# A change to a kernel

A Trainium2 kernel in raw Bass. Each change is traced through the code before it is run; then its result is given, and at the end why.

## The inputs

From the reference program:

~~~python
D_MODEL = 1024
BATCH = 1
SEQ = 256
DEPTH = 2
N_MIXERS = 2
PLE_DIM = 256
FFN_HIDDEN = ((8 * D_MODEL // 3 + 255) // 256) * 256
DA_HEADS = 8
DA_HEAD_DIM = D_MODEL // (2 * DA_HEADS)
Q_BLOCK = 128
NA_HEADS = 16
NA_HEAD_DIM = D_MODEL // NA_HEADS
GRID_W = 64
NA_KR = 8
NA_KC = 16
NORM_EPS = 1e-6
SUBLN_EPS = 1e-5
DEPTH_2 = 1
N_META = 16
D_MIX = D_MODEL
HEAD_DIM = 64
D_ATTN = D_MIX // 2
N_ATTN_HEADS = D_ATTN // HEAD_DIM
D_CONV = D_MIX - D_ATTN
N_CONV_GROUPS = D_CONV // HEAD_DIM
CONV_WIDTH = 3
D_FF = 4 * D_MODEL
EPS = 1e-5
NEG_INF = -1e30
D_IN_PROJ = 3 * D_ATTN + N_ATTN_HEADS + 3 * D_CONV
_drawn_inputs = setup_inputs
def setup_inputs(seed=0):
    out = dict(first_inputs(seed))
    for name, value in second_inputs(seed + 1).items():
        if name != "x":
            out[name + "_2"] = value
    return out
def setup_inputs(seed=0):
    import zlib
    import numpy as np
    out = dict(_drawn_inputs(seed))
    spreads = {}
    factors = {'norm_ple': 4.416,
     'da_lambda_k1': 8.0,
     'da_lambda_q2': 8.0,
     'out_norm_g_2': 3.834,
     'norm_mlp_g_2': 3.586,
     'final_norm_g_2': 2.697}
    for name, (base, spread) in spreads.items():
        noise = np.random.default_rng([zlib.crc32(name.encode()), seed]).standard_normal(out[name].shape)
        drawn = base * np.exp(spread * noise) if base else spread * noise
        out[name] = __import__('jax').numpy.asarray(drawn.astype(out[name].dtype))
    for name, factor in factors.items():
        out[name] = (out[name] * factor).astype(out[name].dtype)
    return out
~~~

## The kernel

This version passes the check below. Parts that the changes do not touch are left out, as marked.

~~~python
import math
from contextlib import ExitStack
import concourse.bass as bass
from concourse import mybir
ALU = mybir.AluOpType
ACT = mybir.ActivationFunctionType
F32 = mybir.dt.float32
F32R = mybir.dt.float32r
I32 = mybir.dt.int32
AX_X = mybir.AxisListType.X
P = 128
D = 1024
S = 256
TB = S // P
META = 16
T = META + S
KD = D // P
X0 = 64
XP = X0 + S
UNIT = 2048
# ... lines 21 to 26 stand in the diff
EPS_HEAD = 1e-5
EPS_2 = 1e-5
HEAD_SCALE = 0.125
MASKED = -1e30
GRID = 64
KR, KC = 8, 16
NEAR = 384
RUN = 5 * 31 + 64
class Order:
    def __init__(self, sem, keys):
        self.sem = sem
        self.place = {k: n + 1 for n, k in enumerate(keys)}
        assert len(self.place) == len(keys)
    def nth(self, *key):
        return self.place[key]
def two_blocks_kernel(nc, t, out):
    ctx = ExitStack()
    with ctx:
        def sb(name, shape, dt=F32):
            return ctx.enter_context(nc.sbuf_tensor(name, shape, dt))
        def sem(name):
            return ctx.enter_context(nc.semaphore(name))
        units = []
# ... lines 50 to 62 left out
        PARTS = [("q", 0), ("k", 0), ("v", 0), ("k", 1), ("v", 1), ("q", 2), ("k", 2), ("v", 2), ("q", 3), ("k", 3), ("v", 3)]
        first = {}
# ... lines 65 to 98 left out
        for kh in range(2):
# ... lines 100 to 113 left out
        wh = sb("wh", [P, RING, UNIT], F32R)
        wl = sb("wl", [P, RING, UNIT], F32R)
        h = sb("h", [P, TB, D])
        hn = sb("hn", [P, TB, D])
        xh = sb("xh", [P, KD, XP], F32R)
        xl = sb("xl", [P, KD, XP], F32R)
# ... lines 120 to 130 left out
        ident = sb("ident", [P, P])
        ones = sb("ones", [P, P])
        stat = sb("stat", [P, 48])
        rstd = sb("rstd", [P, 24])
# ... lines 135 to 139 left out
        r_cols = sb("r_cols", [P, T])
# ... lines 141 to 146 left out
        lam = sb("lam", [P, 4])
        gain_rows = sb("gain_rows", [KD, P])
        gain_cols = sb("gain_cols", [P, KD])
# ... lines 150 to 158 left out
        bank = [ctx.enter_context(nc.psum_tensor(f"bank{i}", [P, 512], F32)) for i in range(8)]
# ... lines 160 to 163 left out
        near = b_reg[:, :].rearrange("p (h m) -> p h m", h=16)
# ... lines 165 to 168 left out
        lams = pt[:, 0, 0:256].rearrange("p (v d) -> p v d", v=4)
        lam_out = pt[:, 0, 256:320]
        sub_col = sb("sub_col", [P, 1])
        dist_i = b_reg[:, 8 * NEAR:9 * NEAR].bitcast(I32)
        dist_f = b_reg[:, 9 * NEAR:10 * NEAR]
        dist_n = b_reg[:, 10 * NEAR:11 * NEAR]
        meta_gain = v_reg[0:META, 0:D]
# ... lines 176 to 197 left out
        wf_h = ah[:, :].rearrange("p (k m) -> p k m", k=KD)
        wf_l = al[:, :].rearrange("p (k m) -> p k m", k=KD)
        meta_s = k_reg[0:META, 0:D]
        meta_n = k_reg[0:META, D:2 * D]
        def tok(b):
            return slice(X0 + b * P, X0 + (b + 1) * P)
        NORMS = ["mix0", "ffn0", "ple0", "mix1", "ffn1", "ple1", "fin1", "mix2", "ffn2", "fin2"]
        BC = [(b, c) for b in range(2) for c in range(2)]
# ... lines 206 to 212 stand in the diff
                TURNS += [(f"ple{l}", *k) for k in CB]
        SQ, NRM = [], []
        for n in NORMS:
# ... lines 216 to 218 left out
            elif n != "mix2":
                SQ += [(n, *k) for k in (BC if n == "mix0" else CB)]
                NRM += [(n, *k) for k in (CB if n in LATER + ["fin2"] else BC)] if n != "mix0" else []
            if n == "mix0":
                SQ.append(("meta", 0, 0))
                NRM.append(("meta", 0, 0))
        ATT = [(l, i) for l in range(3) for i in range(16)]
        ITS = [(l, j, b) for l in range(3) for j in range(ffn_shape[l][0]) for b in range(2)]
        s_raw = [sem(f"raw_landed{i}") for i in range(RAW)]
        s_hi = sem("unit_hi")
        s_lo = sem("unit_lo")
        s_used = sem("unit_used")
        sumsq = Order(sem("sumsq"), SQ)
# ... lines 232 to 241 stand in the diff
        q_ready = Order(sem("q_ready"), [(l, c) for l in range(2) for c in (0, 2, 3)])
        q_scaled = Order(sem("q_scaled"), [(1, 0), (1, 2), (1, 3), (2, 0), (2, 1)])
        diag_ready = Order(sem("diag_ready"), [("mix0",), ("mix1",), ("mix2",)])
        r_spread = Order(sem("r_spread"), [("mix0",), ("mix1",), ("mix2",)])
        r_ready = Order(sem("r_ready"), [("mix0",), ("mix1",), ("mix2",)])
# ... lines 247 to 282 left out
        a_hi = Order(sem("a_hi"), ITS)
        a_lo = Order(sem("a_lo"), ITS)
        s_dve = sem("dve_own")
# ... lines 286 to 294 stand in the diff
        s_meta = sem("meta_landed")
        s_small = sem("small_landed")
        s_lamv = sem("lambda_landed")
        s_emb = sem("emb_landed")
        s_bv = sem("bias_v_landed")
        s_rpb = sem("rpb_landed")
        s_late = sem("late_landed")
# ... lines 302 to 307 stand in the diff
        s_fdone = sem("f_product_done")
        s_fabs = sem("f_abs_ready")
        s_fe = sem("f_exp_ready")
# ... lines 311 to 332 left out
        s_store = sem("stored")
        def used(eng, u):
            eng.wait_ge(s_used, u + 1)
# ... lines 336 to 348 stand in the diff
        def up_bank(j, b):
            return bank[2 * b] if j == 0 else bank[4 + b]
        def pp_bank(b, n):
# ... lines 352 to 373 left out
        def _(sp):
            def load_x(c):
                cols = slice(512 * c, 512 * c + 512)
                for b in range(TB):
                    sp.dma_start(h[:, b, cols], t["x"][0].rearrange("(b p) n -> p b n", p=P)[:, b, cols]).then_inc(s_x[c], 16)
            load_x(0)
            for i in range(NU):
                if i >= RAW:
# ... lines 382 to 390 stand in the diff
                for c0, c1, src in units[i]:
                    sp.dma_start(dst[:, :, c0:c1], src).then_inc(s_raw[i % RAW], 16)
            for c in range(2):
                for b in range(TB):
                    sp.wait_ge(s_final[b], c + 1)
                    cols = slice(512 * c, 512 * c + 512)
                    sp.dma_start(out[0].rearrange("(b p) n -> p b n", p=P)[:, b, cols], hn[:, b, cols]).then_inc(s_store, 16)
            sp.wait_ge(s_store, 16 * 2 * TB)
# ... lines 399 to 405 stand in the diff
            own = [0]
            def link(ins):
                own[0] += 1
                ins.then_inc(s_pool, 1)
                pool.wait_ge(s_pool, own[0])
# ... lines 411 to 413 left out
            def load_gain(n):
                if n >= 3:
                    wait(pool, normed, NORMS[n - 2], 1, 1)
                pool.dma_start(gains[:, n % 2, :], gain_of[n].partition_broadcast(P)).then_inc(s_gain[n % 2], 16)
            link(nc.gpsimd.memset(ident[:, :], 0.0))
            nc.gpsimd.affine_select(out=ident[:, :], in_=ident[:, :], compare_op=ALU.not_equal, fill=1.0, base=0,
                                    pattern=[[-1, P]], channel_multiplier=1).then_inc(s_ident, 1)
            nc.gpsimd.iota(dist_i, pattern=[[-1, NEAR]], base=P, channel_multiplier=1).then_inc(s_dist, 1)
            pool.dma_start(meta_s, t["meta_tokens_2"]).then_inc(s_meta, 16)
            pool.dma_start(meta_gain, t["norm_mix_g_2"][0].partition_broadcast(META)).then_inc(s_meta, 16)
# ... lines 424 to 430 stand in the diff
            with nc.allow_non_contiguous_dma("biases and convolution weights, a few KB"):
                pool.dma_start(sub_col[:, :], t["da_subln"][0].rearrange("(p o) -> p o", o=1)).then_inc(s_small, 16)
                pool.dma_start(bias_q[:, :], t["na_b_qkv"][0, 0:2 * D].rearrange("(g p) -> p g", p=P)).then_inc(s_small, 16)
# ... lines 434 to 437 left out
                for at in (0, 64):
                    pool.dma_start(bf[at:at + 8, :], t["b_f_2"].rearrange("a h -> h a")).then_inc(s_small, 16)
# ... lines 440 to 455 left out
            for r in range(2):
                for c in range(GRID):
                    src = bass.AP(tensor=rpb.tensor, offset=(5 - r) * 31 + KC - 1 - c, ap=[[15 * 31, 16], [1, RUN]])
                    row = GRID * r + c
                    pool.dma_start(runs[row:row + 1, :].rearrange("p (h x) -> p h x", h=16),
                                   src.unsqueeze(0)).then_inc(s_rpb, 16)
# ... lines 462 to 519 left out
        def _(act):
            own = [0]
            split = [0]
            def link(ins):
                own[0] += 1
                ins.then_inc(s_act, 1)
                act.wait_ge(s_act, own[0])
            def split_to(n):
                while split[0] < min(n, NU):
                    i = split[0]
                    act.wait_ge(s_raw[i % RAW], landed[i])
                    if i >= RING:
                        used(act, i - RING)
                    nc.scalar.activation(wh[:, i % RING, :], raw[:, i % RAW, :], ACT.Copy).then_inc(s_hi, 1)
                    split[0] += 1
            def square(name, b, c, junk, src=h):
                i = 4 * NORMS.index(name) + 2 * b + c
                nc.scalar.activation(junk, src[:, b, 512 * c:512 * c + 512], ACT.Square, scale=D ** -0.5,
                                     accum_out=stat[:, i:i + 1]).then_inc(sumsq.sem, 1)
# ... lines 539 to 544 left out
            def turn_hi(name, b, c):
                wait(act, turned, name, b, c)
                if name == "att0":
                    act.wait_ge(s_small, 16 * 9)
                nc.scalar.activation(xh[:, 4 * c:4 * c + 4, tok(b)],
                                     turn_bank(name, b, c)[:, :].rearrange("p (k s) -> p k s", k=4),
                                     ACT.Copy, scale=sub_col[:, 0:1] if name == "att0" else 1.0).then_inc(turned_hi.sem, 1)
# ... lines 552 to 600 stand in the diff
                g, b = s // 2, s % 2
                wait(act, shifted, l, s)
                if l < 2:
                    for m in range(2):
                        ins = nc.scalar.activation(prob[:, s % 3, 256 * m:256 * m + 256], prob[:, s % 3, 256 * m:256 * m + 256],
                                                   ACT.Exp, scale=-1.0, bias=row_neg[:, s % 3, m:m + 1],
                                                   accum_out=row_sum[:, b, 2 * g + m:2 * g + m + 1])
                    ins.then_inc(exped.sem, 1)
                else:
                    n = META + P * (b + 1)
                    nc.scalar.activation(prob_2(s, n), prob_2(s, n), ACT.Exp, scale=-1.0,
                                         bias=row_neg[:, s % 4, 0:1],
                                         accum_out=row_sum[:, b, g:g + 1]).then_inc(exped.sem, 1)
            def copy_turned(l, i):
# ... lines 615 to 620 left out
                nc.scalar.activation(pt[:, i % 2, 0:n], bank[6][:, 0:n], ACT.Copy).then_inc(p_copied.sem, 1)
            def attention_step(l, s):
# ... lines 623 to 629 left out
                if l == 0 and 0 <= e < 16 and e % 4 == 3:
                    g = e // 4
                    wait(act, valued, 0, e)
                    nc.scalar.activation(hn[:, :, 256 * g:256 * g + 256],
                                         bank[7][:, :].rearrange("p (b n) -> p b n", b=TB), ACT.Copy).then_inc(o_out0.sem, 1)
# ... lines 635 to 639 left out
                    for b in range(TB):
                        for m in range(2):
                            at, col = P * (2 * b + m), 4 * b + 2 * (g % 2) + m
# ... lines 643 to 651 stand in the diff
                for j in range(n_it):
                    u = first["up", l, j]
# ... lines 654 to 657 left out
                    for b in range(TB):
# ... lines 659 to 664 left out
                        if l < 2:
                            ins = nc.scalar.activation(e_s[:, b, 0:256], up_bank(j, b)[:, 0:256], ACT.Tanh,
                                                       scale=r_half[:, LATER.index(name), b:b + 1])
# ... lines 668 to 671 left out
                    for b in range(TB):
                        wait(act, a_turned, l, j, b)
                        nc.scalar.activation(ah[:, 0:256 * kt].rearrange("p (k s) -> p k s", s=S)[:, :, b * P:(b + 1) * P],
                                             bank[6 + b][:, 0:kt * P].rearrange("p (k s) -> p k s", s=P),
                                             ACT.Copy).then_inc(a_hi.sem, 1)
                split_to(first["down", l, n_it - 1] + dn + 3)
            for l in range(LAYERS):
# ... lines 679 to 686 left out
                def head_norms(c, b):
                    wait(act, head_root, c)
                    for m in range(4):
                        dst = hn[:, b, 512 * c + P * m:512 * c + P * (m + 1)]
                        at = 8 * c + 4 * b + m
                        ins = nc.scalar.activation(dst, dst, ACT.Copy, scale=hst[:, at:at + 1])
                    ins.then_inc(heads0.sem, 1)
                def v_copy(c):
                    used(act, first["v", 0, c])
                    cols = slice(256 * c, 256 * c + 256)
                    for b in range(TB):
                        ins = nc.scalar.activation(v_s[:, b, cols], part_bank("v", c)[:, S * b:S * b + S], ACT.Copy,
                                                   scale=rstd[:, b:b + 1])
# ... lines 700 to 706 stand in the diff
                nc.scalar.activation(ah[:, 512:1024], bank[6][:, :], ACT.Copy).then_inc(emb_hi.sem, 1)
                if l == 0:
                    wait(act, turned, "meta", 0, 0)
                    nc.scalar.activation(xh[:, :, X0 - META:X0], bank[7][:, 0:P].rearrange("p (k s) -> p k s", k=KD),
                                         ACT.Copy).then_inc(turned_hi.sem, 1)
# ... lines 712 to 747 left out
                wait(act, sumsq, f"ffn{l}", 1, 1)
# ... lines 749 to 753 left out
                for n in range(2):
# ... lines 755 to 759 left out
                    for b in range(TB):
# ... lines 761 to 769 left out
                        nc.scalar.activation(prob[:, b, :], bank[2 * b + 1 if n == 0 else 4 + b][:, :], ACT.Tanh,
                                             scale=r_half[:, LATER.index(name), b:b + 1]).then_inc(gate_e.sem, 1)
# ... lines 772 to 828 left out
            for i in range(2):
                act.wait_ge(s_ynormed, i + 1)
                nc.scalar.activation(xh[:, 4 + 2 * i:6 + 2 * i, X0:XP], y_s[:, 2 * i:2 * i + 2, :],
                                     ACT.Copy).then_inc(turned_hi.sem, 1)
# ... lines 833 to 839 left out
            for c in range(2):
                cols = slice(512 * c, 512 * c + 512)
                wait(act, normed, "fin2", 1, c)
                nc.scalar.activation(hn[:, 1, cols], hn[:, 1, cols], ACT.Copy,
                                     scale=rstd[:, 19:20]).then_inc(s_final[1], 1)
        @block.tensor
        def _(pe):
            def unit(u):
                pe.wait_ge(s_lo, split_count(u))
                return wh[:, u % RING, :], wl[:, u % RING, :]
# ... lines 850 to 854 left out
            def x_of(k, cols):
                return xh[:, k, cols], xl[:, k, cols]
# ... lines 857 to 867 stand in the diff
                wait(pe, normed, name, b, c)
                turn(name, b, c)
# ... lines 870 to 872 left out
            def tokens_unit(u, kh, banks, name, first_kh, last_kh, cols=(tok(0), tok(1)), signal=None, fine=False):
                w_hi, w_lo = (w.rearrange("p (k n) -> p k n", k=4) for w in unit(u))
# ... lines 875 to 887 left out
            def features_unit(u, kh, dst, shared, cols, name, fine=False, free=None, signal=None):
                w_hi, w_lo = (w.rearrange("p (k n) -> p k n", k=4) for w in unit(u))
                for b in range(TB):
                    need(name, b, kh)
                for m in range(4):
# ... lines 893 to 901 left out
                    elif signal and kh == 1:
                        ins.then_inc(signal, 1)
                    if fine or m % 2 == 1:
                        yield
            def first_unit(steps, name, spots):
# ... lines 907 to 925 stand in the diff
                    pass
            def spread_root(name, dst):
                wait(pe, diag_ready, name)
                pe.wait_ge(s_ident, 3)
                nc.tensor.matmul(dst[:, 0:S], ones[:, :], diag, start=True, stop=True).then_inc(r_spread.sem, 1)
            def pair(first_bank):
                return lambda m: bank[first_bank + m // 2][:, 256 * (m % 2):256 * (m % 2) + 256]
# ... lines 933 to 1008 left out
            def feed_forward(l):
# ... lines 1010 to 1027 left out
                for j in range(1, n_it + 1):
# ... lines 1029 to 1037 left out
                    for d in range(dn):
                        w_hi, w_lo = (w.rearrange("p (k n) -> p k n", k=2) for w in unit(first["down", l, j - 1] + d))
# ... lines 1040 to 1056 left out
            def meta_turn():
                wait(pe, normed, "meta", 0, 0)
                for k in range(KD):
                    ins = nc.tensor.transpose(bank[7][:, META * k:META * k + META], meta_n[:, k * P:(k + 1) * P],
                                              ident[0:META, 0:META])
                ins.then_inc(turned.sem, 1)
            pe.wait_ge(s_ident, 1)
            for l in range(LAYERS):
# ... lines 1065 to 1082 stand in the diff
                    dst = part_bank(part, c)
                    at = PARTS.index((part, c))
# ... lines 1085 to 1096 stand in the diff
                            else:
                                ins = three(dst[:, half], (w_hi[:, k, i * P:(i + 1) * P], w_lo[:, k, i * P:(i + 1) * P]),
                                            x_of(k, x_cols), i == 0 and k == 0, k == KD - 1)
                        if i == 1:
                            ins.then_inc(s_used, 1)
                        yield
                u = first["q", l, 0]
                if l == 0:
                    first_pair(x_cols)
# ... lines 1106 to 1113 stand in the diff
                for b in range(TB):
                    for k in range(2):
                        ins = nc.tensor.transpose(bank[6][:, S * k + b * P:S * k + (b + 1) * P],
                                                  p_s[:, b, k * P:(k + 1) * P], ident[:, :])
# ... lines 1118 to 1148 left out
                run(tokens_unit(first["wo", l] + 2, 1, (bank[0], bank[2]), f"att{l}", 0, 1, signal=summed.sem))
                last = tokens_unit(first["wo", l] + 3, 1, (bank[1], bank[3]), f"att{l}", 0, 1, signal=summed.sem)
# ... lines 1151 to 1155 left out
                w_hi, w_lo = (w.rearrange("p (k n) -> p k n", k=2) for w in unit(first["pp", l]))
# ... lines 1157 to 1255 left out
        def _(dve):
            own = [0]
            split = [0]
            def link(ins):
                own[0] += 1
                ins.then_inc(s_dve, 1)
                dve.wait_ge(s_dve, own[0])
            def split_to(n):
                while split[0] < min(n, NU):
                    i = split[0]
                    dve.wait_ge(s_hi, split_count(i))
                    nc.vector.tensor_tensor(wl[:, i % RING, :], raw[:, i % RAW, :],
                                            wh[:, i % RING, :].bitcast(F32), ALU.subtract).then_inc(s_lo, 1)
                    split[0] += 1
            def inv_root(y, x, signal=None):
                rows, n = x.shape
                m, t_ = root_m[0:rows, 0:n], root_t[0:rows, 0:n]
                nc.vector.tensor_scalar(m, x, -0.5, None, ALU.mult)
                link(nc.vector.tensor_scalar(y.bitcast(I32), x.bitcast(I32), -0.5, float(0x5F3759DF), ALU.mult, ALU.add))
                for step in range(3):
                    if n == 1:
                        link(nc.vector.scalar_tensor_tensor(out=t_, in0=y, scalar=m, in1=y, op0=ALU.mult, op1=ALU.mult))
                    else:
                        link(nc.vector.tensor_tensor(t_, y, y, ALU.mult))
                        link(nc.vector.tensor_tensor(t_, t_, m, ALU.mult))
                    ins = nc.vector.scalar_tensor_tensor(out=y, in0=t_, scalar=1.5, in1=y, op0=ALU.add, op1=ALU.mult)
                    if signal and step == 2:
                        ins.then_inc(signal, 1)
                    else:
                        link(ins)
            def gain_there(i):
                dve.wait_ge(s_gain[i % 2], 16 * ((i + 1) // 2))
            def row_roots(name, eps, signal=None):
                i = NORMS.index(name)
                wait(dve, sumsq, name, 1, 1)
                parts = stat[:, 4 * i:4 * i + 4].rearrange("p (b c) -> p b c", b=TB)
                link(nc.vector.scalar_tensor_tensor(out=root_x[:, 0:2], in0=parts[:, :, 0], scalar=eps, in1=parts[:, :, 1],
                                                    op0=ALU.add, op1=ALU.add))
                r_ = rstd[:, 2 * i:2 * i + 2]
                inv_root(r_, root_x[:, 0:2], signal)
                return r_
# ... lines 1297 to 1309 left out
            def diagonal(name, r_):
                for b in range(TB):
                    ins = nc.vector.tensor_scalar(diag[:, b * P:(b + 1) * P], ident[:, :], r_[:, b:b + 1], None, ALU.mult)
                ins.then_inc(diag_ready.sem, 1)
# ... lines 1314 to 1400 left out
            def head_sums(g):
                wait(dve, head_sq, 2, g)
                for b in range(TB):
                    at = 8 * b + 4 * g
# ... lines 1405 to 1430 left out
            def feed_forward(l):
# ... lines 1432 to 1434 left out
                for j in range(n_it):
# ... lines 1436 to 1453 left out
                    for b in range(TB):
                        wait(dve, a_hi, l, j, b)
                        v = (slice(None), slice(None), slice(b * P, (b + 1) * P))
                        nc.vector.tensor_tensor(al[:, 0:256 * kt].rearrange("p (k s) -> p k s", s=S)[v],
                                                bank[6 + b][:, 0:kt * P].rearrange("p (k s) -> p k s", s=P),
                                                ah[:, 0:256 * kt].bitcast(F32).rearrange("p (k s) -> p k s", s=S)[v],
                                                ALU.subtract).then_inc(a_lo.sem, 1)
                u = first["down", l, n_it - 1] + dn
                split_to(u + 3)
                def done(n, b):
                    if (n, b) == (1, 1):
                        used(dve, u - 1)
# ... lines 1466 to 1528 stand in the diff
                                                   r_cols[:, META:T].unsqueeze(1).to_broadcast([P, 2, S]), ALU.mult)
                def q_over_rms(c):
                    used(dve, first["q", l, c] + (1 if c == 0 else 0))
                    wait(dve, r_ready, f"mix{l}")
                    for i in range(2 if c == 0 else 1):
                        src = bank[i] if c == 0 else part_bank("q", c)
                        g = 2 * c + 2 * i
                        if l == 1:
                            ins = over_rms(q_t, g, src)
                        else:
                            ins = nc.vector.scalar_tensor_tensor(out=q_t[:, g:g + 2, :],
                                                                 in0=src[:, :].rearrange("p (g s) -> p g s", g=2),
                                                                 scalar=HEAD_SCALE,
                                                                 in1=r_cols[:, META:T].unsqueeze(1).to_broadcast([P, 2, S]),
                                                                 op0=ALU.mult, op1=ALU.mult)
                    ins.then_inc((q_ready if l == 0 else q_scaled).sem, 1)
                def k_out(c):
                    used(dve, first["k", l, c])
                    ins = over_rms(k_t, 2 * c, part_bank("k", c))
                    if l == 1:
                        link(ins)
                        for m in range(2 * c, 2 * c + 2):
                            ins = nc.vector.tensor_scalar(k_t[:, m, :], k_t[:, m, :], bias_q[:, 8 + m:9 + m], None, ALU.add)
                    ins.then_inc(k_ready.sem, 1)
                def v_out(c):
# ... lines 1554 to 1557 left out
                    src = part_bank("v", c)[:, :].rearrange("p (b n) -> p b n", b=TB)
                    dve.wait_ge(s_bv, 16)
                    for b in range(TB):
                        at = 2 * NORMS.index("mix1") + b
                        ins = nc.vector.scalar_tensor_tensor(out=v_s[:, b, cols], in0=src[:, b, :], scalar=rstd[:, at:at + 1],
# ... lines 1563 to 1572 stand in the diff
                if l == 0:
# ... lines 1574 to 1580 stand in the diff
                    for s in steps:
                        attention_step(l, s)
# ... lines 1583 to 1585 left out
                    if slot % 2 == 1:
                        {"q": q_over_rms, "k": k_out, "v": v_out}[part](c)
# ... lines 1588 to 1607 left out
                for n in range(2):
# ... lines 1609 to 1613 left out
                    for b in range(TB):
# ... lines 1615 to 1620 left out
                        nc.vector.tensor_tensor(h[:, b, 512 * n:512 * n + 512], h[:, b, 512 * n:512 * n + 512],
                                                prob[:, b, :], ALU.add).then_inc(added.sem, 1)
# ... lines 1623 to 1755 left out
LAM_INIT = 0.8 - 0.6 * math.exp(-0.3 * 0)
LATER = ["ffn0", "ple0", "mix1", "ffn1", "ple1", "ffn2"]
# ... lines 1758 to 1772 left out
~~~

## The check

Each version is built for the chip and then run in the instruction-level simulator with its race detector on. The run must end, and the outputs must be finite and agree with the reference within bounds. A version can fail by a data race, a semaphore race, a deadlock, NaN or inf, wrong values, a read of memory that it has not written, or a refusal by the build. The simulator fills memory that was never written with NaN and refuses most reads of bytes that still belong to an earlier tile.

## Change 1, to the kernel above

~~~diff
--- before.py
+++ after.py
@@ -21,6 +21,7 @@
 RAW = 4
 RING = 4
 LAYERS = 2
+PIECED = 4
 FFN = 2816
 FF2 = 4096
 EPS = 1e-6
@@ -206,7 +207,7 @@
         CB = [(b, c) for c in range(2) for b in range(2)]
         TURNS = []
         for l in range(3):
-            TURNS += [(f"mix{l}", *k) for k in CB] + ([("meta", 0, 0)] if l == 0 else [])
+            TURNS += [(f"mix{l}", *k) for k in CB] if l else [("meta", 0, 0)]
             TURNS += [(f"att{l}", b, c) for c in range(2) for b in range(2)]
             TURNS += [(f"ffn{l}", *k) for k in CB]
             if l < 2:
@@ -232,10 +233,11 @@
         normed = Order(sem("normed"), NRM)
         rooted = Order(sem("rooted"), [(n,) for n in LATER if n != "mix1"])
         turned = Order(sem("turned"), [k for k in TURNS if (k[0], k[2]) != ("att2", 1)])
-        HALVED = [k for k in TURNS if (k[0], k[2]) != ("mix0", 0)]
+        HALVED = TURNS
         turned_hi = Order(sem("turned_hi"), HALVED)
         turned_lo = Order(sem("turned_lo"), HALVED)
-        FIRST = [(k, 0) for k in range(4)] + [(k, 1) for k in range(4)]
+        FIRST = [(c, k) for c in range(2) for k in range(4)]
+        first_turned = Order(sem("first_blocks_turned"), FIRST)
         first_hi = Order(sem("first_blocks_hi"), FIRST)
         first_lo = Order(sem("first_blocks_lo"), FIRST)
         QUARTERS = [(l, c) for l in range(2) for c in range(4)]
@@ -286,9 +288,9 @@
         s_act = sem("act_own")
         s_pool = sem("pool_own")
         s_pe = sem("pe_own")
-        s_x = [sem(f"x_landed{b}") for b in range(TB)]
+        s_x = [sem(f"x_columns_landed{c}") for c in range(2)]
         s_gain = [sem(f"gain_landed{i}") for i in range(2)]
-        s_first = [sem(f"first_unit_landed{k}") for k in range(8)]
+        s_piece = [[sem(f"unit{u}_piece{k}_landed") for k in range(4)] for u in range(PIECED)]
         s_gain_first = sem("gain_first_landed")
         s_gturned = sem("gain_first_turned")
         s_gcols = sem("gain_cols_ready")
@@ -302,6 +304,8 @@
         s_ident = sem("ident_ready")
         s_dist = sem("dist_ready")
         s_near = sem("near_ready")
+        s_abs = sem("distances_ready")
+        s_slopes = sem("slopes_ready")
         s_lamr = sem("lambda_ready")
         s_consts2 = sem("consts2_ready")
         s_wf = sem("wf_ready")
@@ -336,13 +340,10 @@
         def wait(eng, order, *key):
             eng.wait_ge(order.sem, order.nth(*key))
         def split_count(u):
-            return 4 * (u + 1) if u < 2 else u + 7
-        def first_bank(b, k):
-            at = 6 if b == 0 else (7, 2, 3, 3)[k]
-            return bank[at][:, k * P:(k + 1) * P]
+            return 4 * (u + 1) if u < PIECED else u + 1 + 3 * PIECED
+        def first_bank(c, k):
+            return bank[((6, 7, 2, 3), (4, 5, 6, 7))[c][k]][:, 0:S]
         def turn_bank(name, b, c):
-            if (name, c) == ("mix0", 1):
-                return bank[4 + b]
             if name in ("att0", "att1") and c == 0:
                 return bank[b]
             return bank[6 + b]
@@ -382,9 +383,10 @@
                     sp.wait_ge(s_lo, split_count(i - RAW))
                 dst = raw[:, i % RAW, :]
                 dst = dst.rearrange("p (k n) -> p k n", n=units[i][-1][1])
-                if i < 2:
+                if i < PIECED:
+                    n = dst.shape[1] // 4
                     for k in range(4):
-                        sp.dma_start(dst[:, k, :], units[i][0][2][:, k, :]).then_inc(s_first[4 * i + k], 16)
+                        sp.dma_start(dst[:, n * k:n * k + n, :], units[i][0][2][:, n * k:n * k + n, :]).then_inc(s_piece[i][k], 16)
                         if (i, k) == (0, 1):
                             load_x(1)
                     continue
@@ -399,7 +401,7 @@
         landed = []
         count = [0] * RAW
         for i in range(NU):
-            count[i % RAW] += 16 * len(units[i]) if i >= 2 else 0
+            count[i % RAW] += 16 * len(units[i]) if i >= PIECED else 0
             landed.append(count[i % RAW])
         @block.gpsimd
         def _(pool):
@@ -424,7 +426,7 @@
             nc.gpsimd.memset(r_cols[:, 0:META], 1.0).then_inc(s_ident, 1)
             pool.wait_ge(s_ident, 2)
             nc.gpsimd.memset(ones[:, :], 1.0).then_inc(s_ident, 1)
-            pool.wait_ge(s_first[7], 16)
+            pool.wait_ge(s_piece[1][3], 16)
             for v, name in enumerate(("da_lambda_q1", "da_lambda_k1", "da_lambda_q2", "da_lambda_k2")):
                 pool.dma_start(lams[:, v, :], t[name][0].partition_broadcast(P)).then_inc(s_lamv, 16)
             pool.dma_start(p_s, t["p"][0, 0].rearrange("(b p) n -> p b n", p=P)).then_inc(s_emb, 16)
@@ -552,49 +554,45 @@
             def turns_hi(name, c):
                 for b in range(TB):
                     turn_hi(name, b, c)
-            def gained_hi(b, c, k):
-                return nc.scalar.activation(xh[:, 4 * c + k, tok(b)], first_bank(b, k) if c == 0 else
-                                            turn_bank("mix0", b, c)[:, k * P:(k + 1) * P], ACT.Copy,
-                                            scale=gain_cols[:, 4 * c + k:4 * c + k + 1])
-            def first_turn_hi(b, c):
-                wait(act, turned, "mix0", b, c)
-                for k in range(4):
-                    ins = gained_hi(b, c, k)
-                ins.then_inc(turned_hi.sem, 1)
+            def gained_hi(c, k):
+                wait(act, first_turned, c, k)
+                nc.scalar.activation(xh[:, 4 * c + k, X0:XP], first_bank(c, k), ACT.Copy,
+                                     scale=gain_cols[:, 4 * c + k:4 * c + k + 1]).then_inc(first_hi.sem, 1)
             def split_block(u, k):
+                act.wait_ge(s_piece[u][k], 16)
                 nc.scalar.activation(wh[:, u, 512 * k:512 * k + 512], raw[:, u, 512 * k:512 * k + 512],
                                      ACT.Copy).then_inc(s_hi, 1)
             act.dma_start(gain_rows[:, :], t["norm_mix"][0].rearrange("(k p) -> k p", p=P)).then_inc(s_gain_first, 16)
             act.wait_ge(s_gturned, 1)
-            nc.scalar.activation(gain_cols[:, :], bank[3][:, 0:KD], ACT.Copy).then_inc(s_gcols, 1)
+            nc.scalar.activation(gain_cols[:, :], bank[5][:, 0:KD], ACT.Copy).then_inc(s_gcols, 1)
             act.wait_ge(s_gcols, 1)
-            wait(act, turned, "mix0", 0, 0)
             for k in range(4):
-                gained_hi(0, 0, k).then_inc(first_hi.sem, 1)
-            wait(act, turned, "mix0", 1, 0)
+                gained_hi(0, k)
             for k in range(4):
-                gained_hi(1, 0, k).then_inc(first_hi.sem, 1)
-                if k == 2:
-                    continue
-                for at in (2, 3) if k == 3 else (k,):
-                    act.wait_ge(s_first[at], 16)
-                    split_block(0, at)
-            for b in range(TB):
-                first_turn_hi(b, 1)
+                split_block(0, k)
             for k in range(4):
-                act.wait_ge(s_first[4 + k], 16)
+                gained_hi(1, k)
                 split_block(1, k)
-            split[0] = 2
-            split_to(3)
-            for b in range(TB):
-                for c in range(2):
-                    square("mix0", b, c, hn[:, b, 512 * c:512 * c + 512])
+            for k in range(4):
+                split_block(2, k)
+                square("mix0", k // 2, k % 2, hn[:, k // 2, 512 * (k % 2):512 * (k % 2) + 512])
+            for k in range(4):
+                split_block(3, k)
+            split[0] = PIECED
             act.wait_ge(s_meta, 32)
             nc.scalar.activation(meta_n, meta_s, ACT.Square, scale=D ** -0.5,
                                  accum_out=stat[0:META, 40:41]).then_inc(sumsq.sem, 1)
-            split_to(4)
+            def spread_root(name, src):
+                wait(act, r_spread, name)
+                nc.scalar.activation(r_cols[:, META:T], src[:, 0:S], ACT.Copy).then_inc(r_ready.sem, 1)
+            spread_root("mix0", bank[4])
+            split_to(5)
             act.wait_ge(s_lamr, 1)
             nc.scalar.activation(lam[:, 2:4], lam[:, 0:2], ACT.Exp).then_inc(s_lamr, 1)
+            act.wait_ge(s_abs, 1)
+            for hd in range(8):
+                ins = nc.scalar.activation(near[:, hd, :], dist_f, ACT.Copy, scale=-(2.0 ** -(hd + 1)))
+            ins.then_inc(s_slopes, 1)
             def exponentials(l, s):
                 if s >= 16:
                     return
@@ -643,9 +641,6 @@
                             ins = nc.scalar.activation(p_in[:, at:at + P], hn[:, b, P * (2 * g + m):P * (2 * g + m + 1)],
                                                        ACT.Square, accum_out=hst_m[:, 8 * (g // 2) + col:8 * (g // 2) + col + 1])
                     ins.then_inc(head_sq.sem, 1)
-            def spread_root(name, src):
-                wait(act, r_spread, name)
-                nc.scalar.activation(r_cols[:, META:T], src[:, 0:S], ACT.Copy).then_inc(r_ready.sem, 1)
             def feed_forward(l):
                 n_it, kt, dn = ffn_shape[l]
                 name = f"ffn{l}"
@@ -700,7 +695,8 @@
                     ins.then_inc(v_ready.sem, 1)
                 u = first["q", l, 0]
                 split_to(u + 2 + 3)
-                spread_root(f"mix{l}", bank[4])
+                if l == 1:
+                    spread_root("mix1", bank[4])
                 q_out(0)
                 split_to(first["k", l, 0] + 4)
                 wait(act, emb_turned, l)
@@ -857,11 +853,11 @@
             def need(name, b, c):
                 wait(pe, turned_lo, name, b, c)
             def turn(name, b, c):
-                if c == 1 and name != "mix0" and not name.startswith("att"):
+                if c == 1 and not name.startswith("att"):
                     need(name, b, 0)
                 for k in range(4):
                     ins = nc.tensor.transpose(turn_bank(name, b, c)[:, k * P:(k + 1) * P],
-                                              (h if name == "mix0" else hn)[:, b, (4 * c + k) * P:(4 * c + k + 1) * P],
+                                              hn[:, b, (4 * c + k) * P:(4 * c + k + 1) * P],
                                               ident[:, :])
                 ins.then_inc(turned.sem, 1)
             def norm_turn(name, b, c):
@@ -907,19 +903,24 @@
                 for at, _ in enumerate(steps):
                     if at in spots:
                         norm_turn(name, spots.index(at), 1)
+            def first_turns(c):
+                pe.wait_ge(s_x[c], 32)
+                for k in range(4):
+                    for b in range(TB):
+                        ins = nc.tensor.transpose(first_bank(c, k)[:, b * P:(b + 1) * P],
+                                                  h[:, b, (4 * c + k) * P:(4 * c + k + 1) * P], ident[:, :])
+                    ins.then_inc(first_turned.sem, 1)
             def first_pair(cols):
                 for kh in range(2):
                     w_hi, w_lo = (w[:, kh, :].rearrange("p (k n) -> p k n", k=4) for w in (wh, wl))
                     for k in range(4):
-                        for b in range(TB):
-                            if kh == 0:
-                                wait(pe, first_lo, k, b)
-                            elif k == 0:
-                                need("mix0", b, 1)
+                        wait(pe, first_lo, kh, k)
                         pe.wait_ge(s_lo, 4 * kh + k + 1)
                         for m in range(4):
                             ins = three(pair(0)(m), (w_hi[:, k, m * P:(m + 1) * P], w_lo[:, k, m * P:(m + 1) * P]),
                                         x_of(4 * kh + k, cols), kh == 0 and k == 0 and m % 2 == 0, kh == 1 and k == 3)
+                        if (kh, k) == (0, 1):
+                            first_turns(1)
                     ins.then_inc(s_used, 1)
             def run(steps):
                 for _ in steps:
@@ -1065,18 +1066,9 @@
                 mix = f"mix{l}"
                 if l == 0:
                     pe.wait_ge(s_gain_first, 16)
-                    nc.tensor.transpose(bank[3][:, 0:KD], gain_rows[:, :], ident[0:KD, 0:KD]).then_inc(s_gturned, 1)
-                    for b in range(TB):
-                        if b == 0:
-                            pe.wait_ge(s_x[0], 32)
-                        if b == 1:
-                            pe.wait_ge(s_gcols, 1)
-                        for k in range(4):
-                            ins = nc.tensor.transpose(first_bank(b, k), h[:, b, k * P:(k + 1) * P], ident[:, :])
-                        ins.then_inc(turned.sem, 1)
-                    pe.wait_ge(s_x[1], 32)
-                    for b in range(TB):
-                        turn(mix, b, 1)
+                    nc.tensor.transpose(bank[5][:, 0:KD], gain_rows[:, :], ident[0:KD, 0:KD]).then_inc(s_gturned, 1)
+                    first_turns(0)
+                    pe.wait_ge(s_gcols, 1)
                 x_cols = slice(X0, XP)
                 def quarter(part, c):
                     u = first[part, l, c]
@@ -1085,12 +1077,15 @@
                     if at >= 3:
                         before, bc = PARTS[max(at - 4, 0)]
                         wait(pe, {"q": q_ready, "k": k_ready, "v": v_ready}[before], l, bc)
-                    w_hi, w_lo = (w.rearrange("p (k n) -> p k n", k=KD) for w in unit(u))
+                    hi_lo = (wh[:, u % RING, :], wl[:, u % RING, :]) if u < PIECED else unit(u)
+                    w_hi, w_lo = (w.rearrange("p (k n) -> p k n", k=KD) for w in hi_lo)
                     for i in range(2):
                         half = slice(S * i, S * i + S)
                         for k in range(KD):
+                            if u < PIECED and i == 0 and k % 2 == 0:
+                                pe.wait_ge(s_lo, 4 * u + k // 2 + 1)
                             if part == "v":
-                                if (l, k // 4) != (0, 0):
+                                if l > 0:
                                     need(mix, i, k // 4)
                                 ins = three(dst[:, half], x_of(k, tok(i)), (w_hi[:, k, :], w_lo[:, k, :]),
                                             i == 0 and k == 0, k == KD - 1)
@@ -1106,8 +1101,12 @@
                 else:
                     first_unit(features_unit(u, 0, pair(0), True, x_cols, mix, fine=True), mix, (1, 2))
                     run(features_unit(u + 1, 1, pair(0), True, x_cols, mix))
-                spread_root(mix, bank[4])
-                run(quarter("k", 0))
+                if l == 0:
+                    run(quarter("k", 0))
+                    spread_root(mix, bank[4])
+                else:
+                    spread_root(mix, bank[4])
+                    run(quarter("k", 0))
                 if l == 0:
                     meta_turn()
                 pe.wait_ge(s_emb, 16 * (l + 1))
@@ -1466,63 +1465,49 @@
                     else:
                         wait(dve, summed, f"dn{l}", n, b)
                 add_scale(f"dn{l}", f"ple{l}" if l < 2 else "fin2", done)
-            def gained_lo(b, c, k):
+            def gained_lo(c, k):
+                wait(dve, first_hi, c, k)
                 at = 4 * c + k
-                return nc.vector.scalar_tensor_tensor(out=xl[:, at, tok(b)],
-                                                      in0=first_bank(b, k) if c == 0 else
-                                                      turn_bank("mix0", b, c)[:, k * P:(k + 1) * P],
-                                                      scalar=gain_cols[:, at:at + 1], in1=xh[:, at, tok(b)].bitcast(F32),
-                                                      op0=ALU.mult, op1=ALU.subtract)
-            def first_turn_lo(b, c):
-                wait(dve, turned_hi, "mix0", b, c)
-                for k in range(4):
-                    ins = gained_lo(b, c, k)
-                ins.then_inc(turned_lo.sem, 1)
+                nc.vector.scalar_tensor_tensor(out=xl[:, at, X0:XP], in0=first_bank(c, k), scalar=gain_cols[:, at:at + 1],
+                                               in1=xh[:, at, X0:XP].bitcast(F32), op0=ALU.mult,
+                                               op1=ALU.subtract).then_inc(first_lo.sem, 1)
             def split_block(u, k):
                 at = slice(512 * k, 512 * k + 512)
                 dve.wait_ge(s_hi, 4 * u + k + 1)
                 nc.vector.tensor_tensor(wl[:, u, at], raw[:, u, at], wh[:, u, at].bitcast(F32),
                                         ALU.subtract).then_inc(s_lo, 1)
             dve.wait_ge(s_gcols, 1)
-            wait(dve, first_hi, 3, 0)
+            for c in range(2):
+                for k in range(4):
+                    gained_lo(c, k)
+                    split_block(c, k)
             for k in range(4):
-                gained_lo(0, 0, k).then_inc(first_lo.sem, 1)
+                split_block(2, k)
+            diagonal("mix0", row_roots("mix0", EPS))
             for k in range(4):
-                wait(dve, first_hi, k if k < 2 else 3, 1)
-                gained_lo(1, 0, k).then_inc(first_lo.sem, 1)
-                split_block(0, k)
-            for b in range(TB):
-                first_turn_lo(b, 1)
-            for k in range(4):
-                split_block(1, k)
-            split[0] = 2
-            split_to(3)
-            diagonal("mix0", row_roots("mix0", EPS))
-            wait(dve, sumsq, "meta", 0, 0)
-            dve.wait_ge(s_meta, 32)
-            link(nc.vector.tensor_scalar(stat[0:META, 40:41], stat[0:META, 40:41], EPS_2, None, ALU.add))
-            inv_root(rstd[0:META, 20:21], stat[0:META, 40:41])
-            nc.vector.scalar_tensor_tensor(out=meta_n, in0=meta_s, scalar=rstd[0:META, 20:21], in1=meta_gain,
-                                           op0=ALU.mult, op1=ALU.mult).then_inc(normed.sem, 1)
-            split_to(4)
-            dve.wait_ge(s_lamv, 64)
-            for m in range(2):
-                ins = nc.vector.tensor_tensor_reduce(out=lam_out, in0=lams[:, 2 * m, :], in1=lams[:, 2 * m + 1, :],
-                                                     scale=1.0, scalar=0.0, op0=ALU.mult, op1=ALU.add,
-                                                     accum_out=lam[:, m:m + 1])
-                if m == 0:
-                    link(ins)
-            ins.then_inc(s_lamr, 1)
-            dve.wait_ge(s_dist, 1)
-            link(nc.vector.tensor_copy(dist_f, dist_i))
-            link(nc.vector.tensor_scalar(dist_n, dist_f, -1.0, None, ALU.mult))
-            link(nc.vector.tensor_tensor(dist_f, dist_f, dist_n, ALU.max))
-            for hd in range(8):
-                ins = nc.vector.tensor_scalar(near[:, hd, :], dist_f, -(2.0 ** -(hd + 1)), None, ALU.mult)
-            link(ins)
-            dve.wait_ge(s_lamr, 2)
-            nc.vector.tensor_scalar(lam[:, 0:1], lam[:, 2:3], lam[:, 3:4], LAM_INIT, ALU.subtract, ALU.add).then_inc(s_lamr, 1)
-            dve.wait_ge(s_lamr, 3)
+                split_block(3, k)
+            split[0] = PIECED
+            def distances():
+                dve.wait_ge(s_dist, 1)
+                link(nc.vector.tensor_copy(dist_f, dist_i))
+                link(nc.vector.tensor_scalar(dist_n, dist_f, -1.0, None, ALU.mult))
+                nc.vector.tensor_tensor(dist_f, dist_f, dist_n, ALU.max).then_inc(s_abs, 1)
+            def lambda_sums():
+                dve.wait_ge(s_lamv, 64)
+                for m in range(2):
+                    ins = nc.vector.tensor_tensor_reduce(out=lam_out, in0=lams[:, 2 * m, :], in1=lams[:, 2 * m + 1, :],
+                                                         scale=1.0, scalar=0.0, op0=ALU.mult, op1=ALU.add,
+                                                         accum_out=lam[:, m:m + 1])
+                    if m == 0:
+                        link(ins)
+                ins.then_inc(s_lamr, 1)
+            def meta_norm():
+                wait(dve, sumsq, "meta", 0, 0)
+                dve.wait_ge(s_meta, 32)
+                link(nc.vector.tensor_scalar(stat[0:META, 40:41], stat[0:META, 40:41], EPS_2, None, ALU.add))
+                inv_root(rstd[0:META, 20:21], stat[0:META, 40:41])
+                nc.vector.scalar_tensor_tensor(out=meta_n, in0=meta_s, scalar=rstd[0:META, 20:21], in1=meta_gain,
+                                               op0=ALU.mult, op1=ALU.mult).then_inc(normed.sem, 1)
             for l in range(LAYERS):
                 def over_rms(dst, g, src):
                     return nc.vector.tensor_tensor(dst[:, g:g + 2, :], src[:, :].rearrange("p (g s) -> p g s", g=2),
@@ -1563,10 +1548,19 @@
                                                              in1=bias_v[:, cols], op0=ALU.mult, op1=ALU.add)
                     ins.then_inc(v_ready.sem, 1)
                 u = first["q", l, 0]
-                split_to(u + 2 + 3)
-                q_over_rms(0)
-                split_to(first["k", l, 0] + 4)
-                k_out(0)
+                if l == 0:
+                    distances()
+                    lambda_sums()
+                    q_over_rms(0)
+                    meta_norm()
+                    wait(dve, normed, "meta", 0, 0)
+                    k_out(0)
+                    split_to(u + 2 + 3)
+                else:
+                    split_to(u + 2 + 3)
+                    q_over_rms(0)
+                    split_to(first["k", l, 0] + 4)
+                    k_out(0)
                 wait(dve, emb_hi, l)
                 nc.vector.tensor_tensor(al[:, 512:1024], bank[6][:, :], ah[:, 512:1024].bitcast(F32),
                                         ALU.subtract).then_inc(emb_lo.sem, 1)
@@ -1574,7 +1568,14 @@
                     wait(dve, turned_hi, "meta", 0, 0)
                     nc.vector.tensor_tensor(xl[:, :, X0 - META:X0], bank[7][:, 0:P].rearrange("p (k s) -> p k s", k=KD),
                                             xh[:, :, X0 - META:X0].bitcast(F32), ALU.subtract).then_inc(turned_lo.sem, 1)
-                if l == 1:
+                if l == 0:
+                    split_to(first["k", l, 0] + 4)
+                    dve.wait_ge(s_lamr, 2)
+                    nc.vector.tensor_scalar(lam[:, 0:1], lam[:, 2:3], lam[:, 3:4], LAM_INIT, ALU.subtract,
+                                            ALU.add).then_inc(s_lamr, 1)
+                    dve.wait_ge(s_lamr, 3)
+                    dve.wait_ge(s_slopes, 1)
+                else:
                     dve.wait_ge(s_near, 16)
                 for slot, steps in enumerate(STEPS):
                     part, c = part_of_slot(slot)
~~~

### Trace

1. Hunks in order.
- `PIECED = 4`: weight units 0 to 3 arrive in four pieces.
- `TURNS` loses the `mix0` keys; `HALVED = TURNS`; `FIRST` becomes (c, k); new order `first_turned`.
- `s_piece[u][k]` replaces `s_first`; new `s_abs`, `s_slopes`.
- `split_count` and `first_bank(c, k)` rewritten: banks (6,7,2,3) then (4,5,6,7), columns 0:256.
- SP: pieced loads into `raw`; `landed` counts from unit 4.
- Pool waits on `s_piece[1][3]`.
- ACT: `gained_hi`, `split_block`, `gain_cols` from `bank[5]`, squares of `h` moved, `spread_root("mix0")` moved up, `near` slopes moved to ACT.
- PE: `first_turns`, called at the start and inside `first_pair`; gain transpose into `bank[5]`; piecewise waits in `quarter`; `spread_root` after `quarter("k", 0)` for l = 0.
- DVE: `gained_lo`, reordered splits, `distances`, `lambda_sums`, `meta_norm`, lambda finish moved later.

2. Counts. `s_hi` and `s_lo` rise in the order unit 0 pieces (1 to 4), unit 1 (5 to 8), unit 2 (9 to 12), unit 3 (13 to 16) on both engines. `split_count(3) = 16`, `split_count(4) = 4 + 1 + 12 = 17`, `split_count(5) = 18`. The waits `4 * u + k + 1` and `4 * u + k // 2 + 1` match this. SP refills slot 0 for i = 4 after `s_lo >= split_count(0) = 4`, when all pieces of slot 0 have been read by both engines. `landed[4] = 16 * len(units[4])`, since units 0 to 3 add nothing to `s_raw`. The numbering is consistent.

3. Piece geometry. For unit 2, `quarter` views the unit with `k=KD`, so 8 rows of 256; `n = 8 // 4 = 2` rows make 512 columns, the slice that `split_block` reads. PE at k = 0, 2, 4, 6 waits for `s_lo` 9, 10, 11, 12. The loads use `units[i][0][2]` only; the list of sources per unit is left out.

4. Bank reuse in `first_turns(1)`. It is issued after (kh, k) = (0, 1), so PE has passed `wait(pe, first_lo, 0, 0)` and `(0, 1)`. Those signals come from the DVE reads of banks 6 and 7, each behind `wait(dve, first_hi, c, k)`. Banks 6 and 7 are therefore free when (1, 2) and (1, 3) overwrite them. Bank 5 held the gain transpose; `pe.wait_ge(s_gcols, 1)` precedes `first_pair`. Bank 4 is fresh, and `pair(0)` uses banks 0 and 1. Each (c, k) has a bank to itself while it is read, ACT before DVE. Reuse is ordered here.

5. Early deadlock check. PE (0, 0) needs `first_lo` 1 and `s_lo` 1; ACT does four `gained_hi(0, k)` and four `split_block(0, k)`, needing only `first_turns(0)` and the DMAs. `gained_hi(1, 0)` needs `first_turned` 5, issued after (0, 1), which needs `s_lo` 2 only. Later, DVE runs `split_block(2, 0..3)`, then `row_roots` on the four squares, which ACT interleaves with unit 2. PE runs `quarter("k", 0)`, then `spread_root` waits on `diag_ready`. ACT `spread_root("mix0")` comes after `split_block(3, k)`. `q_over_rms(0)` gets `r_ready` 1 from it. ACT `split_to(5)` needs `used(0)`, already given. `s_lamr` runs 1 (DVE), 2 (ACT), 3 (DVE). No cycle appears in these lines.

6. Bank 4 for the spread. PE waited on `first_lo` (1, 0) in `first_pair`, so its readers are done before the matmul with `start=True`. `part_bank` is left out, so the bank of `quarter("k", 0)` cannot be compared with bank 4.

7. Removed waits on ACT and the reads of `h`. Question: is `square("mix0", ...)` still ordered after the x loads? ACT waited on `first_turned` (0, k) and (1, k); PE gave these after `s_x[0] >= 32` and `s_x[1] >= 32`. Both halves have landed. `s_x[c]` is waited only at its full 32.

8. `meta_norm` and `inv_root` scratch. The diagonal's `inv_root` is linked to its end, and `meta_norm` follows on DVE. `meta_n` is written by the ACT square, then by DVE behind `wait(dve, sumsq, "meta", 0, 0)`. `meta_n` and `meta_s` alias `k_reg`, and `meta_gain` aliases `v_reg`. `wait(dve, normed, "meta", 0, 0)` covers the DVE read of `meta_s` before `k_out(0)` writes `k_t[:, 0:2, :]`. On PE, `meta_turn` still reads `meta_n = k_reg[0:META, D:2 * D]`; two rows of 256 in `k_t` would stay below column 1024, but the definition of `k_t` is left out. ACT `v_copy` follows `wait(act, turned, "meta", 0, 0)`, which lies behind `normed`, so `meta_gain` is finished with.

9. `near` on ACT. It reads `dist_f` (b_reg columns 3456 to 3840) behind `act.wait_ge(s_abs, 1)` and writes heads 0 to 7 (columns 0 to 3072), which do not overlap. An activation Copy with an immediate scale on SBUF fp32 computes `scale * in`, the same product as before. The eight writes are disjoint; the Trainium skill, PSUM — Partial Sum Buffer, gives the ScalarE queue as strict FIFO but does not state completion order for it, so the single increment on the last one is taken as the kernel's usual convention, not as proven. DVE reads `near` after `dve.wait_ge(s_slopes, 1)`. The later overwrite of `b_reg` for layer 1 is in left-out lines.

10. Removed `need(mix, i, k // 4)` for l = 0. `xh` and `xl` for all eight k are covered by the `first_lo` waits in `first_pair`. With `mix0` gone, `meta` is first in `turned`, `turned_hi` and `turned_lo`, and all three lose the same producers.

11. Banks 6 and 7 later. The embedding transposes and `meta_turn` write them after PE passed `first_lo` (1, 2) and (1, 3). Ordered.

12. Lambda. `lam_out` and `lams` alias `pt`; `lambda_sums` ends before `s_lamr` 1, which ACT waits on well before `copy_turned`. `r_cols` is read by `k_out(0)` after the `r_ready` wait in `q_over_rms(0)`. DVE `split_to(5)` now follows `k_out(0)`; PE needs unit 4 only after the transposes, and `emb_hi` waits on ACT `split_to(first["k", 0, 0] + 4)` = unit 5, needing `used(1)` and slot 1 freed at `s_lo` 8. ACT `q_out(0)` is left out.

13. Weighing. The printed lines show matching counts, no cycle and no unordered access. The riskiest new access is the overwrite of banks 6 and 7 in `first_turns(1)`, closed by `wait(pe, first_lo, kh, k)` at (0, 0) and (0, 1). What remains open lies in left-out aliases and `part_bank`, where a race would be the likeliest fault. The forecast is that the version passes.

Verdict before the run: it passes the check (chance of passing: 66 in 100).

### Result

The version passed the check. It also gave the right result on a Trainium2 chip.

## Why change 1 passed

A near version failed with a data race:

~~~text
PsumBankConflict: PSUM bank conflict (core 0): DVE READ(bank4) and the earlier Activation READ(bank4) both use PSUM bank 4, partitions 0-31, and nothing orders them: the earlier instruction is Activation instruction #24 and engine DVE is only synchronized with Activation instructions through #15.
Prior Instruction I-738 : ACT Activation out=[dt.float32r@xh_set+2304:[[2560, 128], [1, 128]]] in=[dt.float32@bank4_set+384:[[512, 128], [1, 128]], 0, dt.float32@gain_cols_set+7:[[8, 128], [1, 1]], 0] func=ActivationFunctionType.Copy  update:S[first_blocks_hi]++1
[cut]
~~~

From that version to this one (the hunks that bear on the fault; 3 others are left out):

~~~diff
--- before.py
+++ after.py
@@ -234,8 +234,9 @@
         rooted = Order(sem("rooted"), [(n,) for n in LATER if n != "mix1"])
         turned = Order(sem("turned"), [k for k in TURNS if (k[0], k[2]) != ("att2", 1)])
-        HALVED = [k for k in TURNS if k[0] != "mix0"]
+        HALVED = TURNS
         turned_hi = Order(sem("turned_hi"), HALVED)
         turned_lo = Order(sem("turned_lo"), HALVED)
-        FIRST = [(0, k, b) for b in range(TB) for k in range(4)] + [(1, k, b) for k in range(4) for b in range(TB)]
+        FIRST = [(c, k) for c in range(2) for k in range(4)]
+        first_turned = Order(sem("first_blocks_turned"), FIRST)
         first_hi = Order(sem("first_blocks_hi"), FIRST)
         first_lo = Order(sem("first_blocks_lo"), FIRST)
@@ -341,10 +342,7 @@
         def split_count(u):
             return 4 * (u + 1) if u < PIECED else u + 1 + 3 * PIECED
-        def first_bank(b, k):
-            at = 6 if b == 0 else (7, 2, 3, 3)[k]
-            return bank[at][:, k * P:(k + 1) * P]
+        def first_bank(c, k):
+            return bank[((6, 7, 2, 3), (4, 5, 6, 7))[c][k]][:, 0:S]
         def turn_bank(name, b, c):
-            if (name, c) == ("mix0", 1):
-                return bank[4 + b]
             if name in ("att0", "att1") and c == 0:
                 return bank[b]
@@ -557,8 +555,8 @@
                 for b in range(TB):
                     turn_hi(name, b, c)
-            def gained_hi(b, c, k):
-                return nc.scalar.activation(xh[:, 4 * c + k, tok(b)], first_bank(b, k) if c == 0 else
-                                            turn_bank("mix0", b, c)[:, k * P:(k + 1) * P], ACT.Copy,
-                                            scale=gain_cols[:, 4 * c + k:4 * c + k + 1])
+            def gained_hi(c, k):
+                wait(act, first_turned, c, k)
+                nc.scalar.activation(xh[:, 4 * c + k, X0:XP], first_bank(c, k), ACT.Copy,
+                                     scale=gain_cols[:, 4 * c + k:4 * c + k + 1]).then_inc(first_hi.sem, 1)
             def split_block(u, k):
                 act.wait_ge(s_piece[u][k], 16)
@@ -567,20 +565,12 @@
             act.dma_start(gain_rows[:, :], t["norm_mix"][0].rearrange("(k p) -> k p", p=P)).then_inc(s_gain_first, 16)
             act.wait_ge(s_gturned, 1)
-            nc.scalar.activation(gain_cols[:, :], bank[3][:, 0:KD], ACT.Copy).then_inc(s_gcols, 1)
+            nc.scalar.activation(gain_cols[:, :], bank[5][:, 0:KD], ACT.Copy).then_inc(s_gcols, 1)
             act.wait_ge(s_gcols, 1)
-            wait(act, turned, "mix0", 0, 0)
             for k in range(4):
-                gained_hi(0, 0, k).then_inc(first_hi.sem, 1)
-            wait(act, turned, "mix0", 1, 0)
+                gained_hi(0, k)
             for k in range(4):
-                gained_hi(1, 0, k).then_inc(first_hi.sem, 1)
-                if k == 2:
-                    continue
-                for at in (2, 3) if k == 3 else (k,):
-                    split_block(0, at)
-            wait(act, turned, "mix0", 1, 1)
+                split_block(0, k)
             for k in range(4):
-                for b in range(TB):
-                    gained_hi(b, 1, k).then_inc(first_hi.sem, 1)
+                gained_hi(1, k)
                 split_block(1, k)
             for k in range(4):
@@ -914,9 +904,16 @@
                     if at in spots:
                         norm_turn(name, spots.index(at), 1)
+            def first_turns(c):
+                pe.wait_ge(s_x[c], 32)
+                for k in range(4):
+                    for b in range(TB):
+                        ins = nc.tensor.transpose(first_bank(c, k)[:, b * P:(b + 1) * P],
+                                                  h[:, b, (4 * c + k) * P:(4 * c + k + 1) * P], ident[:, :])
+                    ins.then_inc(first_turned.sem, 1)
             def first_pair(cols):
                 for kh in range(2):
                     w_hi, w_lo = (w[:, kh, :].rearrange("p (k n) -> p k n", k=4) for w in (wh, wl))
                     for k in range(4):
-                        wait(pe, first_lo, kh, k, 1)
+                        wait(pe, first_lo, kh, k)
                         pe.wait_ge(s_lo, 4 * kh + k + 1)
                         for m in range(4):
@@ -924,7 +921,5 @@
                                         x_of(4 * kh + k, cols), kh == 0 and k == 0 and m % 2 == 0, kh == 1 and k == 3)
                         if (kh, k) == (0, 1):
-                            pe.wait_ge(s_x[1], 32)
-                            for b in range(TB):
-                                turn("mix0", b, 1)
+                            first_turns(1)
                     ins.then_inc(s_used, 1)
             def run(steps):
@@ -1477,11 +1466,10 @@
                         wait(dve, summed, f"dn{l}", n, b)
                 add_scale(f"dn{l}", f"ple{l}" if l < 2 else "fin2", done)
-            def gained_lo(b, c, k):
+            def gained_lo(c, k):
+                wait(dve, first_hi, c, k)
                 at = 4 * c + k
-                return nc.vector.scalar_tensor_tensor(out=xl[:, at, tok(b)],
-                                                      in0=first_bank(b, k) if c == 0 else
-                                                      turn_bank("mix0", b, c)[:, k * P:(k + 1) * P],
-                                                      scalar=gain_cols[:, at:at + 1], in1=xh[:, at, tok(b)].bitcast(F32),
-                                                      op0=ALU.mult, op1=ALU.subtract)
+                nc.vector.scalar_tensor_tensor(out=xl[:, at, X0:XP], in0=first_bank(c, k), scalar=gain_cols[:, at:at + 1],
+                                               in1=xh[:, at, X0:XP].bitcast(F32), op0=ALU.mult,
+                                               op1=ALU.subtract).then_inc(first_lo.sem, 1)
             def split_block(u, k):
                 at = slice(512 * k, 512 * k + 512)
@@ -1490,16 +1478,8 @@
                                         ALU.subtract).then_inc(s_lo, 1)
             dve.wait_ge(s_gcols, 1)
-            wait(dve, first_hi, 0, 3, 0)
-            for k in range(4):
-                gained_lo(0, 0, k).then_inc(first_lo.sem, 1)
-            for k in range(4):
-                wait(dve, first_hi, 0, k if k < 2 else 3, 1)
-                gained_lo(1, 0, k).then_inc(first_lo.sem, 1)
-                split_block(0, k)
-            for k in range(4):
-                for b in range(TB):
-                    wait(dve, first_hi, 1, k, b)
-                    gained_lo(b, 1, k).then_inc(first_lo.sem, 1)
-                split_block(1, k)
+            for c in range(2):
+                for k in range(4):
+                    gained_lo(c, k)
+                    split_block(c, k)
             for k in range(4):
                 split_block(2, k)
~~~

The rule comes from the Trainium skill, PSUM — Partial Sum Buffer: two engines must not use one bank × quadrant at the same time, read against read and disjoint columns included. The message agrees.

In the near version all four k blocks of c = 1, b = 0 sat in `bank[4 + b]`. DVE waited per block, with `wait(dve, first_hi, 1, k, b)`. The message names the ACT side: `bank4_set+384` and `gain_cols_set+7` give k = 3, and `xh_set+2304` = 7 × 320 + 64 gives b = 0. The DVE side is cut off. It is likely `gained_lo(0, 1, 0)`, released by #15: three ACT instructions per k put k = 3 at #24.

The starting kernel shared that bank too. There `first_turn_lo` waited on `turned_hi`, which was raised after all four ACT reads.

This version keeps the per-block waits and changes the layout. `bank[((6, 7, 2, 3), (4, 5, 6, 7))[c][k]][:, 0:S]` gives each block its own bank, with one ACT read and one DVE read per fill. `wait(dve, first_hi, c, k)` orders that pair. The refill of banks 6 and 7 by `first_turns(1)` follows `wait(pe, first_lo, kh, k)` at (0, 0) and (0, 1).

The trace in hindsight. Step 4 decided it: "Each (c, k) has a bank to itself", although step 13 ranked the refill of banks 6 and 7 as the main risk.

Step 5, "needs `s_lo` 2 only", is false: (0, 1) also waits for `first_lo` 2, and `first_turns(1)` waits for `s_x[1]` at 32. Step 10, "all three lose the same producers", is false: `turned` loses four `mix0` keys, while `turned_hi` and `turned_lo` lose two each.

Steps 3, 6, 8, 9 and 12 rested on left-out lines: `units`, `part_bank`, `k_t`, the width of `b_reg`, and `first`. For this input the pass settles those doubts in the checker, and the chip run gave the right result.

To carry over. When a wait between ScalarE and VectorE on PSUM data is split from per-bank to per-block, list the bank of every block. A reader released for one block must not share a bank × quadrant with the other engine's later accesses when nothing orders them, even if both only read and the columns differ.
